# A change to a kernel

A Trainium2 kernel in raw Bass. Each change is traced through the code before it is run; then its result is given, and at the end why.

## The inputs

From the reference program:

~~~python
D_MODEL = 2048
BATCH = 1
SEQ = 256
DEPTH = 1
CHUNK = 64
Q_BLOCK = 128
HEAD_DIM = 128
N_HEADS = 4
BRANCH_W = N_HEADS * HEAD_DIM
N_BRANCH = 3
LEFT_CHUNKS = 8
BAND = (LEFT_CHUNKS + 1) * CHUNK
MAX_REL = 128
N_REL = 2 * MAX_REL + 1
QKVG_COLS = N_BRANCH * 4 * BRANCH_W
IN_COLS = QKVG_COLS + N_HEADS + N_BRANCH * D_MODEL
EPS = 1e-6
NEG = -1e30
CTX_LEN = 256
GRID_W = 64
N_DIR = 2
MIX_WIDTH = D_MODEL
GLA_HEADS = 4
GLA_WIDTH = MIX_WIDTH // 2
GLA_DV = GLA_WIDTH // GLA_HEADS
GLA_DK = GLA_DV // 2
GLA_LR = 16
GLA_NORMALIZER = 16.0
MLSTM_HEADS = 4
MLSTM_WIDTH = MIX_WIDTH - GLA_WIDTH
MLSTM_DV = MLSTM_WIDTH // MLSTM_HEADS
MLSTM_DK = MLSTM_DV // 2
D_FF = 128 * ((8 * D_MODEL // 3 + 127) // 128)
CONV_K = 3
PROJ_SIZES = (GLA_HEADS * GLA_DK, GLA_HEADS * GLA_DK, GLA_WIDTH, GLA_WIDTH, GLA_LR,
              MLSTM_HEADS * MLSTM_DK, MLSTM_HEADS * MLSTM_DK, MLSTM_WIDTH, MLSTM_WIDTH,
              N_DIR * 2 * MLSTM_HEADS)
PROJ_WIDTH = sum(PROJ_SIZES)
def setup_inputs(seed=0):
    out = dict(first_inputs(seed))
    for name, value in second_inputs(seed + 1).items():
        if name != "x":
            out[name + "_2"] = value
    return out
def setup_inputs(seed=0):
    import zlib
    import numpy as np
    out = dict(_drawn_inputs(seed))
    spreads = {}
    factors = {'norm_g': 5.242,
     'b_f': 51.096,
     'b_gate': 8.0,
     'qk_norm_g': 8.0,
     'b_mod_2': 18.256,
     'gla_g_norm_2': 26.152,
     'mlstm_g_norm_2': 200.0,
     'conv_b_2': 64.0,
     'ctx_2': 4.028,
     'c_ctx_2': 3.323,
     'g_norm1_2': 6.475,
     'g_norm2_2': 8.0,
     'gla_w_lr_2': 3.074,
     'gla_b_lr_2': 8.0}
    for name, (base, spread) in spreads.items():
        noise = np.random.default_rng([zlib.crc32(name.encode()), seed]).standard_normal(out[name].shape)
        drawn = base * np.exp(spread * noise) if base else spread * noise
        out[name] = __import__('jax').numpy.asarray(drawn.astype(out[name].dtype))
    for name, factor in factors.items():
        out[name] = (out[name] * factor).astype(out[name].dtype)
    return out
~~~

## The kernel

This version passes the check below. Parts that the changes do not touch are left out, as marked.

~~~python
import concourse.bass as bass
from concourse import mybir
import numpy as np
F32 = mybir.dt.float32
F32R = mybir.dt.float32r
I32 = mybir.dt.int32
ROOT_BITS = 0x5F3759DF
ALU = mybir.AluOpType
ACT = mybir.ActivationFunctionType
AX_X = mybir.AxisListType.X
P = 128
T = 256
RT = T // P
D = 2048
# ... lines 15 to 19 left out
HD = 128
HEADS = 4
BW = HEADS * HD
# ... lines 23 to 29 left out
FCH = FF // P
GDV = 256
# ... lines 32 to 34 left out
UPU = BW // P // UK
# ... lines 36 to 48 left out
B_GATE0, B_UP0, B_PAIRS, B_OUT, B_CTX, B_X, B_OUT2, B_FFN, B_DOWN = 12, 16, 20, 36, 40, 46, 58, 62, 84
# ... lines 50 to 81 left out
    return order, np.concatenate(parts, 1)
def level_constants():
    t = np.arange(P)
    row, col = t[:, None], t[None, :]
    sums, pairs = [], []
    for d in range(2):
        for size in (128, 64, 32, 16, 8, 4, 2):
            mid = col // size * size + size // 2
            if d == 0:
                m = np.where(col >= mid, (row >= mid) & (row <= col), (row > col) & (row < mid))
                pair = (row // size == col // size) & (row % size < size // 2) & (col % size >= size // 2)
            else:
                m = np.where(col < mid, (row >= col) & (row < mid), (row >= mid) & (row < col))
                pair = (row // size == col // size) & (row % size >= size // 2) & (col % size < size // 2)
            sums.append(m / NORMALIZER)
            pairs.append(pair)
        sums.append(np.zeros((P, P)))
        pairs.append(row == col)
    return np.concatenate(sums, 1).astype(np.float32), np.concatenate(pairs, 1).astype(np.float32)
CONST_AT, CONST = constants()
LSUM, LPAIR = level_constants()
LEVELS = 8
KB = 1024
GQ, GK, GV, GG, GLR, MQ, MK, MV, MO, MG = 0, 512, 1024, 2048, 3072, 3088, 3600, 4112, 5136, 6160
CTX_COLS = (MK, MV, MV + NBLK, GK, GV, GV + NBLK)
X_COLS = (MQ, MK, MV, MV + NBLK, GQ, GK, GV, GV + NBLK, MO, MO + NBLK, GG, GG + NBLK)
LR = 16
MODS = 24
MODC = 6 * D
PE_MODS = 8
SUMS = 8
SUM_W = 2 * NBLK
PAIR_SUMS = (2, 3)
def mod_places():
    after, loads, copies = {}, {}, {}
    places = [13 + 21 * m // 2 for m in range(PE_MODS)]
    for m, place in enumerate(places):
        after[place // 8, place % 8] = m
        copies[(place + 2) // 8, (place + 2) % 8 + 2] = m
        for i in range(BU):
            if m or i >= SLOTS:
                at = places[m - 1] + 7 + i if m else 8 + i - SLOTS
                loads.setdefault((at // 8, at % 8), []).append(BU * m + i)
# ... lines 125 to 131 stand in the diff
        for j, u in enumerate(at):
            ops.setdefault(((u - 2) // 8, (u - 2) % 8 + 2), []).append(16 * n + j)
            if j >= 4:
                fetched = at[j - 4] + 4
            elif n - 1 in first:
                fetched = max(first[n - 1][0] + (12 + j) * first[n - 1][1] // 16 + 4, start - 7 + j)
            else:
                fetched = start - 6 + j if n == 0 else 8 * B_OUT + j
            loads.setdefault((fetched // 8, fetched % 8), []).append(16 * n + j)
        folds[(at[-1] + 1) // 8, (at[-1] + 1) % 8] = n
        copies[(at[-1] + 1) // 8, (at[-1] + 1) % 8 + 2] = n
    return ops, loads, folds, copies
MOD_AFTER, MOD_LOADS, MOD_COPIES = mod_places()
SUM_OPS, SUM_LOADS, SUM_FOLDS, SUM_COPIES = sum_places()
class Count:
    def __init__(self, eng, sem):
        self.eng, self.sem, self.n, self.off = eng, sem, 0, 0
    def __call__(self, ins):
        self.n += 1
        ins.then_inc(self.sem, 1)
        self.eng.wait_ge(self.sem, self.n + self.off)
    def iteration(self, first, i):
        self.n, self.off = first, i
def build(nc, a):
    base = (nc.sbuf_base + 31) // 32 * 32
    def at(name, shape, dtype, kb):
        return nc.alloc_sbuf_tensor_at(name, shape, dtype, offset=base + int(kb * KB))
    raw = at("w_raw", [P, SLOTS, UK, NBLK], F32, 0)
    w_hi = at("w_hi", [P, SLOTS, UK, NBLK], F32R, 16)
    w_lo = at("w_lo", [P, SLOTS, UK, NBLK], F32R, 32)
    a_hi = at("a_hi", [P, KC, T], F32R, 48)
    a_lo = at("a_lo", [P, KC, T], F32R, 64)
    cst = at("cst", [P, CONST.shape[1]], F32, 80)
    cs = at("cs", [P, KC, 32], F32, 93.5)
    mrow = at("mrow", [P, NBLK], F32, 95.5)
    mraw = at("mraw", [P, BU, UK, NBLK], F32, 97.5)
    x_sb = at("x_sb", [P, RT, D], F32, 113.5)
    xn = at("xn", [P, RT, D], F32, 113.5)
    diag = at("diag", [P, RT, P], F32, 204.5)
    br = [at(f"br{i}", [P, RT, 4 * BW], F32, 129.5 + 16 * i) for i in range(2)]
    ys_hi = at("ys_hi", [P, NBR * HEADS, T], F32R, 161.5)
    ys_lo = at("ys_lo", [P, NBR * HEADS, T], F32R, 173.5)
# ... lines 174 to 203 left out
    wsm = at("wsm", [P, KC, 2 * LR], F32, 185.5)
# ... lines 205 to 209 left out
    la = at("la", [P, RT, 2, NBLK], F32, 189.5)
    glrT = at("glrT", [32, 2 * T], F32, 169.5)
    spd = at("spd", [P, 2, NBLK], F32, 171.5)
    kexp = [at("kexp0", [P, NBLK], F32, 175.5), at("kexp1", [P, NBLK], F32, 181.5)]
    wlr = at("wlr", [32, 2, NBLK], F32, 177.5)
# ... lines 215 to 219 left out
    sm = at("sm", [P, 4, 2 * LR], F32, 204)
# ... lines 221 to 254 left out
    ps = nc.alloc_psum_tensor("ps", [P, 4, NBLK], F32)
    pA, pB, pC, pD = (ps[:, i] for i in range(4))
# ... lines 257 to 263 left out
    def S(name):
        if name not in sems:
            sems[name] = nc.alloc_semaphore(name)
        return sems[name]
# ... lines 268 to 285 left out
    QKVG_COLS = NBR * 4 * BW
    GATE0 = QKVG_COLS + HEADS
    with nc.Block() as block:
        @block.sync
        def _(sp):
            def unit(q, slot, src):
                if not (isinstance(q, int) and q == 0):
                    sp.wait_ge(lo_done, 4 * q + slot + 1 - SLOTS)
                sp.dma_start(raw[:, slot, 0:src.shape[1], 0:src.shape[2]], src).then_inc(raw_in[slot], 16)
# ... lines 295 to 300 left out
            def sum_unit(n, j):
# ... lines 302 to 305 left out
                src = w_mod[:, j, bass.ds(PE_MODS * NBLK + n * SUM_W, SUM_W)]
                sp.dma_start(mraw[:, j % SLOTS].rearrange("p k c -> p (k c)"), src).then_inc(mod_in[j % SLOTS], 16)
# ... lines 308 to 375 left out
            for i, col in enumerate(CTX_COLS):
                units(w_in2, U_CTX // SLOTS + 2 * i, col, mod=fetches(B_CTX + i))
            for i, col in enumerate(X_COLS):
                units(w_in2, U_X // SLOTS + 2 * i, col, mod=fetches(B_X + i))
# ... lines 380 to 383 left out
            def ffn_units(q, f, n):
                for i in range(BU):
                    slot = i % SLOTS
                    sp.wait_ge(lo_done, 4 * q + i + 1 - SLOTS)
                    dst = raw[:, slot, :, 0:2 * n].rearrange("p k (s c) -> p k s c", s=2)
                    for s in range(2):
                        sp.dma_start(dst[:, :, s], w_up2[:, UK * i:UK * i + UK, s, bass.ds(f, n)]).then_inc(raw_in[slot], 16)
# ... lines 391 to 406 left out
        def _(pool):
# ... lines 408 to 430 left out
            pool.dma_start(wsm[:, :, 0:LR], w_in2[:, :, GLR:GLR + LR]).then_inc(S("wsm_in"), 16)
            pool.dma_start(wsm[:, :, LR:2 * LR], w_in2[:, :, MG:MG + LR]).then_inc(S("wsm_in"), 16)
            pool.dma_start(sx[:, 11, 0:LR], a["mlstm_b_gate_2"].rearrange("o d g h -> o (d g h)")[0].partition_broadcast(P)).then_inc(S("wsm_in"), 16)
            pool.dma_start(wlr[0:LR], a["gla_w_lr_2"].rearrange("o d r k -> r (o d) k")).then_inc(S("wlr_in"), 16)
            pool.dma_start(wlr[LR:LR + 1], a["gla_b_lr_2"]).then_inc(S("wlr_in"), 16)
# ... lines 436 to 465 left out
        def _(act):
# ... lines 467 to 483 left out
            def scaled_rows(dst, src, c):
                for rt in range(RT):
                    cols = slice(c * NBLK, (c + 1) * NBLK)
                    ins = act.activation(dst[:, rt, cols], src[:, rt, cols], ACT.Identity, scale=stat[:, 34 + rt:35 + rt])
                ins.then_inc(S("rows_set"), 1)
            def head(r, h, i):
                hh = HEADS * r + h
                src = br[r % 2]
                if i == (5 if hh == 0 else 4):
# ... lines 493 to 495 left out
                    act.activation(qkgT[:, 0], pA[:, 0:T], ACT.Copy if r == 2 else ACT.Identity, scale=qs)
                    act.activation(qkgT[:, 1], pA[:, T:2 * T], ACT.Copy if r == 2 else ACT.Identity,
                                   scale=ks).then_inc(S("h_qkT"), 1)
                if i == (6 if r < 2 else 5):
                    if r < 2:
                        act.wait_ge(S("h_mx"), 4 * r + h + 1)
                        for rt in range(RT):
                            n = P * (rt + 1)
                            ins = act.activation(probs[:, rt, 0:n], pC[:, rt * T:rt * T + n], ACT.Exp,
                                                 bias=stat[:, 16 + rt:17 + rt], accum_out=stat[:, 20 + rt:21 + rt])
                        ins.then_inc(S("h_exp"), 1)
                    else:
                        act.wait_ge(S("h_L"), hh + 1)
                        me(act.activation(zwork[:, 0], pC[:, 0:3 * P], ACT.Abs))
                        me(act.activation(zwork[:, 0], zwork[:, 0], ACT.Exp, scale=-1.0))
                        act.activation(zwork[:, 0], zwork[:, 0], ACT.Ln, bias=1.0).then_inc(S("h_sp"), 1)
                if i == 8 and r == 2:
                    act.wait_ge(S("h_R"), h + 1)
                    act.activation(probsT[:, :], pC[:, 0:3 * P], ACT.Exp).then_inc(S("h_PTs"), 1)
# ... lines 515 to 527 left out
            def forget_gates(B, i):
                if (B, i) == (2, 6):
                    act.wait_ge(S("f_val"), 1)
                    me(act.activation(fl[:, 3:5, 0:HEADS], fl[:, 1:3, 0:HEADS], ACT.Abs))
                    me(act.activation(fl[:, 3:5, 0:HEADS], fl[:, 3:5, 0:HEADS], ACT.Exp, scale=-1.0))
                    act.activation(fl[:, 3:5, 0:HEADS], fl[:, 3:5, 0:HEADS], ACT.Ln, bias=1.0).then_inc(S("f_sp"), 1)
            def bias_row(n, row_used):
                act.wait_ge(S("ones_set"), 1)
                act.wait_ge(brow_in, 16 * (n + 1))
                act.wait_ge(used, row_used)
                act.activation(brow[0:2, :], bsrc[:, :], ACT.Identity, scale=stat[0:2, 46:47]).then_inc(brow_hi, 1)
            for seg in range(4):
                for b in range(4):
                    B = 4 * seg + b
                    if seg == 3:
                        bias_row(b, U_GATE0 + BU * (b - 1) + 6)
                    for i in range(2, 10):
                        if B == 0:
                            turned("x", i - 2)
                        splits(2 * B, i, i + 1)
                        if seg:
                            head(seg - 1, b, i)
                        else:
                            forget_gates(B, i)
                    act.wait_ge(used, BU * (B + 1))
                    if seg < 3:
                        act.activation(br[seg % 2][:, :, b * BW:(b + 1) * BW], gemm_ps[:, B % 2],
                                       ACT.Silu if b == 3 else ACT.Copy).then_inc(evac_act, 1)
                    else:
                        act.activation(xn[:, :, b * NBLK:(b + 1) * NBLK], gemm_ps[:, B % 2],
                                       ACT.Sigmoid).then_inc(evac_act, 1)
            splits(U_UP0 // SLOTS, 2, UPU * DC + 2)
            with act.Fori(0, DC) as c:
                q = U_PAIRS // SLOTS + 2 * PAIR // SLOTS * c
                for j in range(2):
                    bias_row(DC + 2 * c + j, U_PAIRS + 2 * PAIR * c + (6 if j else 6 - PAIR))
                    splits(q, PAIR * j + 2, PAIR * j + BU + 2)
                    act.wait_ge(used, U_PAIRS + 2 * PAIR * c + PAIR * j + BU)
                    act.wait_ge(evac_dve, DC + 2 * c + j)
                    act.activation(sg[:], gemm_ps[:, 0], ACT.Sigmoid).then_inc(evac_act, 1)
                    splits(q, PAIR * j + BU + 2, PAIR * j + PAIR + 2)
            def sums(src, rt):
                act.activation(xn[:, rt], src[:, rt], ACT.Square, accum_out=stat[:, 32 + rt:33 + rt])
                if rt == RT - 1:
                    act.activation(stat[:, 40:41], gbias[:, 0:1], ACT.Copy).then_inc(S("n_ss"), 1)
            def squares_of(c, src, junk):
                for rt in range(RT):
                    at_col = 48 + DC * rt + c
                    ins = act.activation(junk(rt), src[:, rt, c * NBLK:(c + 1) * NBLK], ACT.Square, accum_out=stat[:, at_col:at_col + 1])
                me(ins)
            def sum_of_parts():
                for rt in range(RT):
# ... lines 580 to 589 stand in the diff
                        turned("merged", i - 2)
                    splits(U_OUT // SLOTS + 2 * c, i, i + 1)
                    if c == 1 and i in (4, 7):
                        if i == 4:
                            act.wait_ge(S("ctx_in"), 16)
                            act.wait_ge(evac_dve, 12)
                        sums(ctx_sb, (i - 4) // 3)
                    if c == 2 and i >= 6:
                        act.wait_ge(S("root_set"), 1)
                        scaled_rows(ctx_sb, ctx_sb, i - 6)
                    if c == DC - 1:
                        turned("ctx", i - 2)
            for cb in range(6):
                for i in range(2, 10):
                    splits(U_CTX // SLOTS + 2 * cb, i, i + 1)
                    if cb == 5:
                        turned("x1", i - 2)
                    if cb == 1 and i in (3, 6):
                        act.wait_ge(evac_dve, 16)
                        sums(xres, (i - 3) // 3)
                    if cb == 3 and i >= 6:
                        act.wait_ge(S("root_set"), 2)
                        scaled_rows(xn, xres, i - 6)
                act.wait_ge(used, U_CTX + BU * (cb + 1))
                dst = cm if cb < 3 else cg
                act.activation(dst[:, :, cb % 3 * NBLK:(cb % 3 + 1) * NBLK], gemm_ps[:, (B_CTX + cb) % 2], ACT.Copy).then_inc(evac_act, 1)
            pre = sx[:, 0:2].rearrange("p a b -> p (a b)").rearrange("p (t d g h) -> p t d g h", t=4, d=2, g=2)
            sp8 = sx[:, 2].rearrange("p (t d h) -> p t d h", t=4, d=2)
            def step(s):
                if s == 13:
                    act.wait_ge(S("m_pre"), 1)
                    for d in range(2):
                        ins = act.activation(sp8[:, :, d], pre[:, :, d, 1], ACT.Abs)
                    me(ins)
                    me(act.activation(sx[:, 2], sx[:, 2], ACT.Exp, scale=-1.0))
                    act.activation(sx[:, 2], sx[:, 2], ACT.Ln, bias=1.0).then_inc(S("m_sp"), 1)
# ... lines 626 to 637 stand in the diff
                    if m >= 2:
                        act.wait_ge(S("g_kend"), m - 1)
                    act.activation(kexp[m % 2][:, :], (pC, pA)[m % 2], ACT.Exp).then_inc(S("g_kexp"), 1)
                if 34 <= s < 62:
                    h, i = (s - 34) // 7, (s - 34) % 7 + 2
                    if i == 2:
                        act.wait_ge(S("m_T"), h + 1)
                        act.activation(mkT[:, :], pA, ACT.Copy, scale=SCALE).then_inc(S("m_kT"), 1)
                    if i in (5, 7):
                        act.wait_ge(S("m_arg"), 2 * h + (i == 7) + 1)
                        act.activation(mpT[:, :], mpT[:, :], ACT.Exp, scale=-1.0).then_inc(S("m_exp"), 1)
                    if i == 8:
                        act.wait_ge(S("m_num"), 2 * h + 2)
                        act.activation(sx[:, 7, 0:4], pC[:, 0:4], ACT.Abs).then_inc(S("m_den"), 1)
                if s == 62:
                    act.wait_ge(S("g_S"), 1)
                    act.activation(state[:, 0].rearrange("p h v -> p (h v)"), ps[:, 0:2].rearrange("p a b -> p (a b)"),
                                   ACT.Copy).then_inc(S("g_state"), 1)
                if 64 <= s <= 96:
                    gla_consume(s - 64)
                if 66 <= s < 70:
                    act.wait_ge(S("m_y"), HEADS)
                    head_squares(HEADS + s - 66, S("y_ss_m"))
                if s in (74, 82, 90, 99):
                    h = (74, 82, 90, 99).index(s)
                    act.wait_ge(S("g_y"), h + 1)
                    head_squares(h, S("y_ss"))
                if s in (73, 81, 89, 98):
                    h = (73, 81, 89, 98).index(s)
                    act.wait_ge(S("g_o"), 4 * h + 4)
                    act.activation(y[:, :, h * GDV:(h + 1) * GDV], pD.rearrange("p (r v) -> p r v", r=RT),
                                   ACT.Copy).then_inc(S("g_y"), 1)
            def head_squares(g, summed):
                for rt in range(RT):
                    me(act.activation(hsq[:, rt], y[:, rt, g * GDV:(g + 1) * GDV], ACT.Square,
                                      accum_out=sx[:, 8, 8 * rt + g:8 * rt + g + 1]))
                act.activation(stat[:, 40:41], gbias[:, 0:1], ACT.Copy).then_inc(summed, 1)
            turn = [0]
            def take():
                act.wait_ge(S("g_ps"), turn[0] + 1)
                turn[0] += 1
                return ps[:, (turn[0] - 1) % 2]
            def gla_consume(k):
# ... lines 681 to 686 left out
                if j == 0 and c == 0:
# ... lines 688 to 690 left out
                    act.activation(gqT[:, 0], bank[:, 0:T], ACT.Copy, scale=SCALE)
                    act.activation(gqT[:, 1], bank[:, T:2 * T], ACT.Copy).then_inc(S("g_free"), 1)
                if j == 0:
# ... lines 694 to 696 left out
                    act.activation(cr[:, c % 2], bank[:, 0:P], ACT.Exp)
                    act.activation(fq[:, gc % 2], bank[:, P:2 * P], ACT.Exp).then_inc(S("g_free"), 1)
# ... lines 699 to 701 left out
                act.activation(ek[:, k % 2].rearrange("p l t -> p (l t)"), bank, ACT.Exp).then_inc(S("g_free"), 1)
            for xb in range(12):
# ... lines 704 to 708 left out
                dst = (xm, xg, gates)[xb // 4][:, :, at_col:at_col + NBLK]
                if xb == 0:
                    act.wait_ge(S("x1_out"), 16)
                act.activation(dst, gemm_ps[:, (B_X + xb) % 2],
                               ACT.Copy if xb < 8 else ACT.Sigmoid if xb < 10 else ACT.Silu).then_inc(evac_act, 1)
            for c in range(DC):
                for i in range(2, 10):
# ... lines 716 to 724 left out
                    if 0 <= n < DC:
                        act.wait_ge(S("gt_ps"), n + 1)
                        act.activation(gtb[:, n * NBLK:(n + 1) * NBLK], pC, ACT.Copy, scale=-1.0).then_inc(S("gt_in"), 1)
# ... lines 728 to 730 left out
            def ffn_hook(b, i, par, start, finish):
# ... lines 732 to 737 left out
                if i == 6 and start:
                    act.wait_ge(S("f_T"), b)
                    src = pA[:, 0:start * T].rearrange("p (f y x) -> p f y x", f=start, y=4)
                    for f in range(start):
                        ins = act.activation(gp[:, f, 1:5, 1:65], src[:, f], ACT.Copy)
                    me(ins)
                    for f in range(start):
                        fc = (b - 1) * 2 + f
                        ins = act.activation(acc[:, f].rearrange("p (y x) -> p y x", y=4), gp[:, f, 0:4, 0:64], ACT.Identity,
                                             scale=cw[:, bass.ds(fc, 1)], bias=cw[:, bass.ds(9 * FCH + fc, 1)])
# ... lines 748 to 783 left out
            act.activation(gt2b[:, :], ps[:].rearrange("p a b -> p (a b)"), ACT.Copy, scale=-1.0).then_inc(S("gt_in"), 1)
# ... lines 785 to 794 left out
        def _(dve):
            me = Count(dve, S("dve_own"))
            def split(q, slot):
                dve.wait_ge(hi_done, 4 * q + slot + 1)
                dve.tensor_tensor(w_lo[:, slot], raw[:, slot], w_hi[:, slot].bitcast(F32), ALU.subtract).then_inc(lo_done, 1)
# ... lines 800 to 811 left out
            def turned(use, g, scale=None, bias=None):
# ... lines 813 to 816 left out
                bank = ps[:, g % 2]
                if scale is None:
                    dve.tensor_copy(tmpT[:, g % 2].rearrange("p a b -> p (a b)"), bank).then_inc(S("tr_val"), 1)
                else:
                    for k in range(UK):
                        kc = UK * g + k
                        b = bias[:, kc:kc + 1] if bias is not None else None
                        ins = dve.tensor_scalar(tmpT[:, g % 2, k], bank[:, k * T:(k + 1) * T], scale[:, kc:kc + 1], b,
                                                ALU.mult, ALU.add if bias is not None else ALU.bypass)
                    ins.then_inc(S("tr_val"), 1)
            def turned_rest(use, g):
                dve.wait_ge(S("tr_hi"), BU * tr_use[use] + g + 1)
                dve.tensor_tensor(a_lo[:, UK * g:UK * g + UK], tmpT[:, g % 2],
                                  a_hi[:, UK * g:UK * g + UK].bitcast(F32), ALU.subtract).then_inc(S("tr_lo"), 1)
# ... lines 831 to 838 left out
            def q_and_k(hh):
                h = hh % HEADS
                return br[hh // HEADS % 2][:, :, 0:2 * BW].rearrange("p r (t c) -> p r t c", t=2)[:, :, :, h * HD:(h + 1) * HD]
# ... lines 842 to 848 left out
            def head(r, h, i):
# ... lines 850 to 889 left out
                if i == 9:
# ... lines 891 to 895 left out
                    dve.tensor_tensor(ys_lo[:, hh], yT[:, :], ys_hi[:, hh].bitcast(F32), ALU.subtract).then_inc(S("h_ylo"), 1)
# ... lines 897 to 948 left out
            def forget_gates(B, i):
                if (B, i) == (3, 8):
                    dve.memset(ones[:, :].bitcast(F32), 1.0)
                    dve.memset(brow[:, :].bitcast(F32), 0.0)
                    dve.tensor_tensor(stat[0:2, 46:47], ident[0:2, 0:1], ident[0:2, 1:2], ALU.subtract).then_inc(S("ones_set"), 1)
# ... lines 954 to 960 left out
                if (B, i) == (2, 8):
                    dve.wait_ge(S("f_sp"), 1)
                    dve.scalar_tensor_tensor(out=fl[:, 5:7, 0:HEADS], in0=fl[:, 1:3, 0:HEADS], scalar=0.0,
                                             in1=fl[:, 3:5, 0:HEADS], op0=ALU.min, op1=ALU.subtract).then_inc(S("f_log"), 1)
# ... lines 965 to 1010 left out
            def mod_vectors(bank, cols, g, bias, parts=4):
# ... lines 1012 to 1018 left out
                me(dve.tensor_tensor(both, bias, both, ALU.add))
# ... lines 1020 to 1034 left out
                        if i == 2:
                            turned("merged", 0)
                        turned_rest("merged", i - 2)
                        if i < 9:
                            turned("merged", i - 1)
                    splits(U_OUT // SLOTS + 2 * c, i, i + 1)
                    modulation(B_OUT + c, i)
                    if c == 2 and i == 3:
                        dve.wait_ge(S("n_ss"), 2)
                        roots()
                    if c == 2 and i == 7:
                        modulation_vectors()
                    if c == DC - 1:
                        turned("ctx", i - 2, vec[:, 108:124], vec[:, 92:108])
                        turned_rest("ctx", i - 2)
                dve.wait_ge(used, U_OUT + BU * (c + 1))
                if c == 0:
                    dve.wait_ge(S("xres_in"), 16)
                xs = xres[:, :, c * NBLK:(c + 1) * NBLK]
                dve.tensor_tensor(xs, gemm_ps[:, c % 2], xs, ALU.add).then_inc(evac_dve, 1)
            def small_parts(n):
                dve.wait_ge(S("s_ps"), n + 1)
                dve.tensor_copy(zparts[:, :], pC[:, 0:T]).then_inc(S("s_parts"), 1)
            def small_sums(n):
                dve.wait_ge(S("s_tok"), n + 1)
                dve.tensor_copy(sm[:, 2 * n:2 * n + 2], pC[:, T:T + 64].rearrange("p (r c) -> p r c", r=RT)).then_inc(S("sm_in"), 1)
                dve.wait_ge(S("sm_in"), n + 1)
            for cb in range(6):
                for i in range(2, 10):
                    splits(U_CTX // SLOTS + 2 * cb, i, i + 1)
                    modulation(B_CTX + cb, i)
                    if cb == 5:
                        turned("x1", i - 2, vec[:, 76:92], vec[:, 60:76])
                        turned_rest("x1", i - 2)
                    if cb == 1 and i == 3:
                        small_parts(0)
                    if cb == 1 and i == 5:
                        small_sums(0)
                    if cb == 2 and i == 4:
                        dve.wait_ge(S("n_ss"), 3)
                        roots()
            pre_all = sx[:, 0:2].rearrange("p a b -> p (a b)")
            pre = pre_all.rearrange("p (t d g h) -> p t d g h", t=4, d=2, g=2)
# ... lines 1078 to 1083 stand in the diff
                if s == 12:
                    small_sums(1)
                    dve.wait_ge(S("wsm_in"), 48)
                    dve.tensor_tensor(pre_all.rearrange("p (t c) -> p t c", t=4), sm[:, :, LR:2 * LR],
                                      sx[:, 11:12, 0:LR].to_broadcast([P, 4, LR]), ALU.add).then_inc(S("m_pre"), 1)
                if s == 14:
                    dve.wait_ge(S("m_sp"), 1)
                    for d in range(2):
                        ins = dve.scalar_tensor_tensor(out=t8(3)[:, :, d], in0=pre[:, :, d, 1], scalar=0.0, in1=t8(2)[:, :, d],
                                                       op0=ALU.min, op1=ALU.subtract)
                    ins.then_inc(S("m_lf"), 1)
                if s == 16:
                    dve.wait_ge(S("m_F"), 1)
                    F = pC[:, P:P + 32].rearrange("p (t d h) -> p t d h", t=4, d=2)
                    for d in range(2):
                        for r, sign in ((0, NORMALIZER), (2, -NORMALIZER)):
                            dve.scalar_tensor_tensor(out=G8[:, r:r + 2, d], in0=F[:, r:r + 2, d], scalar=sign,
                                                     in1=pre[:, r:r + 2, d, 0], op0=ALU.mult, op1=ALU.add)
                    me(dve.tensor_scalar(FM, F[:, 2:4], NORMALIZER, None, ALU.mult))
                    dve.engine_nop().then_inc(S("m_G"), 1)
                if s == 17:
                    dve.wait_ge(S("m_GT"), 1)
                    me(dve.tensor_copy(grows[:, :], pA[0:8, :]))
                    me(dve.tensor_reduce(stat[0:8, 44:45], grows[:, 0:T], AX_X, ALU.max))
                    x = grows[:, T:2 * T]
                    dve.tensor_tensor_scan(mrows[:, 0], x, x, stat[0:8, 44:45], ALU.max, ALU.max)
                    me(dve.tensor_tensor_scan(mrows[:, 1, ::-1], x[:, ::-1], x[:, ::-1], stat[0:8, 44:45], ALU.max, ALU.max))
                    dve.engine_nop().then_inc(S("m_rows"), 1)
                if s == 19:
                    dve.wait_ge(S("m_MT"), 1)
                    M = pB[:, 0:32].rearrange("p (r w d h) -> p r w d h", r=RT, w=2, d=2)
                    for d in range(2):
                        ins = dve.tensor_tensor(FM[:, :, d], M[:, :, d, d], FM[:, :, d], ALU.add)
                    ins.then_inc(S("m_FM"), 1)
                if s == 20:
# ... lines 1119 to 1131 stand in the diff
                    dve.wait_ge(S("g_kexp"), m + 1)
                    dve.tensor_tensor(y[:, t, d * BW:(d + 1) * BW], kexp[m % 2][:, :], cg[:, t, 0:BW], ALU.mult).then_inc(S("g_kend"), 1)
                if 34 <= s < 62:
                    h, i = (s - 34) // 7, (s - 34) % 7 + 2
                    if i == 2:
                        dve.wait_ge(S("m_T"), h + 1)
                        dve.tensor_copy(mqT[:, :], pB[:, 0:T]).then_inc(S("m_qT"), 1)
                    if i in (4, 6):
                        d = i == 6
                        dve.wait_ge(S("m_QK"), h + 1)
                        if h or d:
                            dve.wait_ge(S("m_num"), 2 * h + d)
                        M = pC[:, d * T:(d + 1) * T]
                        for n, (t, lo, hi) in enumerate(tiles[d]):
                            at0 = 2 * P * n
                            ins = dve.tensor_scalar(mpT[:, at0:at0 + hi - lo], M[:, lo:hi], G8[:, t, d, h:h + 1], 0.0,
                                                    ALU.subtract, ALU.max)
                        ins.then_inc(S("m_arg"), 1)
                    if i in (5, 7):
                        d = i == 7
                        dve.wait_ge(S("m_exp"), 2 * h + d + 1)
                        qk = ps[:, 0:2].rearrange("p a b -> p (a b)")
                        for n, (t, lo, hi) in enumerate(tiles[d]):
                            at0 = 2 * P * n
                            dst = mpT[:, at0:at0 + hi - lo]
                            ins = dve.tensor_tensor(dst, qk[:, t * T + lo:t * T + hi], dst, ALU.mult)
                        me(ins)
                        a0, a1 = ((4, 6), (5, 6))[d]
                        for q in (a0, a1):
                            dst = mpT[:, q * P:(q + 1) * P]
                            ins = dve.tensor_tensor(dst, dst, C("le" if d else "ge"), ALU.mult)
                        ins.then_inc(S("m_s"), 1)
                    if i == 8:
                        dve.wait_ge(S("m_den"), h + 1)
                        dve.wait_ge(S("m_em"), 1)
                        em = t8(6, 2)
                        for d in range(2):
                            ins = dve.tensor_tensor(sx[:, 7, 4 + 2 * d:6 + 2 * d], sx[:, 7, 2 * d:2 * d + 2], em[:, :, d, h], ALU.max)
                        me(ins)
                        me(dve.reciprocal(sx[:, 10, 0:4], sx[:, 7, 4:8]))
                        for d in range(2):
                            for rt in range(RT):
                                dst = y[:, rt, D // 2 + h * GDV:D // 2 + (h + 1) * GDV]
                                src = (pD, pA)[d][:, rt * GDV:(rt + 1) * GDV]
                                r = sx[:, 10, 2 * d + rt:2 * d + rt + 1]
                                if d == 0:
                                    ins = dve.tensor_scalar(dst, src, r, None, ALU.mult)
                                else:
                                    ins = dve.scalar_tensor_tensor(out=dst, in0=src, scalar=r, in1=dst, op0=ALU.mult, op1=ALU.add)
# ... lines 1181 to 1183 left out
                if s == 62:
                    dve.wait_ge(S("g_S"), 1)
                    dve.tensor_copy(state[:, 1].rearrange("p h v -> p (h v)"), ps[:, 2:4].rearrange("p a b -> p (a b)")).then_inc(S("g_state"), 1)
# ... lines 1187 to 1246 left out
            for xb in range(12):
                for i in range(2, 10):
                    splits(U_X // SLOTS + 2 * xb, i, i + 1)
                    modulation(B_X + xb, i)
# ... lines 1251 to 1279 left out
            def ffn_hook(b, i, par, start, finish):
# ... lines 1281 to 1284 left out
                if i == 6 and finish:
                    dve.wait_ge(S("f_hi"), b - 1)
                    at_f = bass.ds((b - 2) * 2, finish)
                    dve.tensor_tensor(ft_lo[:, at_f], fv[:, 0:finish], ft_hi[:, at_f].bitcast(F32), ALU.subtract).then_inc(S("f_lo"), 1)
# ... lines 1289 to 1350 left out
        def _(pe):
# ... lines 1352 to 1412 left out
            def turn(use, src, by_diagonal, first, g):
# ... lines 1414 to 1422 left out
                for k in range(UK):
                    for rt in range(RT):
                        kc = UK * g + k
                        out = ps[:, g % 2, k * T + rt * P:k * T + (rt + 1) * P]
                        from_col = (kc + first) % KC * P
                        part = src[:, rt, from_col:from_col + P]
# ... lines 1429 to 1445 left out
            def head(r, h, u):
                hh = HEADS * r + h
                src = br[r % 2]
                qT, kT = qkgT[:, 0], qkgT[:, 1]
                if u == (2 if hh == 0 else 1):
# ... lines 1451 to 1456 left out
                    for rt in range(RT):
                        for t in range(2):
                            s = qkn[:, rt, t] if r < 2 else src[:, rt, t * BW + h * HD:t * BW + (h + 1) * HD]
                            pe.transpose(pA[:, t * T + rt * P:t * T + (rt + 1) * P], s, ident)
                        mm = pe.transpose(pB[:, rt * P:(rt + 1) * P], src[:, rt, 3 * BW + h * HD:3 * BW + (h + 1) * HD], ident)
# ... lines 1462 to 1504 left out
                if u == 6:
                    pe.wait_ge(S("h_PTs"), hh + 1)
                    pe.wait_ge(S("h_gT"), hh + 1)
                    v = src[:, :, 2 * BW + h * HD:2 * BW + (h + 1) * HD]
# ... lines 1509 to 1589 left out
                stacked(zparts).then_inc(S("s_tok"), 1)
            for cb in range(6):
                if cb < 2:
                    pe.wait_ge(evac_dve, 15 + cb)
                else:
                    pe.wait_ge(evac_act, 24 + cb - 1)
                def after(u):
                    modulation(B_CTX + cb, u)
                    if (cb, u) == (0, 7):
                        small_product(0)
                    if (cb, u) == (1, 1):
                        small_stack(0)
                product(U_CTX + BU * cb, 0, (B_CTX + cb) % 2, a_hi, a_lo, BU, after=after,
                        turned="ctx" if cb == 0 else None, turning_next=("x1", xn, False, 0) if cb == 5 else None)
            LF = sx[:, 3].rearrange("p (t d h) -> p t d h", t=4, d=2)
            LAc = lambda t, d: y[:, t, 2 * BW + d * BW:2 * BW + (d + 1) * BW]
            def step(s):
                if s == 7:
                    small_product(1)
                if s == 9:
                    small_stack(1)
                if s == 13:
                    pe.wait_ge(S("m_lf"), 1)
                    F = pC[:, P:P + 32].rearrange("p (t d h) -> p t d h", t=4, d=2)
                    for t, d, terms in ((0, 0, (("suf_ex", 0), ("all", 1))), (1, 0, (("suf_ex", 1),)),
                                        (0, 1, (("pre_ex", 0),)), (1, 1, (("all", 0), ("pre_ex", 1))),
                                        (2, 0, (("pre_in", 2),)), (3, 0, (("all", 2), ("pre_in", 3))),
                                        (2, 1, (("suf_in", 2), ("all", 3))), (3, 1, (("suf_in", 3),))):
                        for n, (name, t2) in enumerate(terms):
                            mm = pe.matmul(F[:, t, d], MT[name], LF[:, t2, d], start=(n == 0), stop=(n == len(terms) - 1))
                    mm.then_inc(S("m_F"), 1)
                if s == 15:
                    pe.wait_ge(S("m_G"), 1)
                    for t in range(4):
                        mm = pe.transpose(pA[0:8, t * P:(t + 1) * P], sx[:, 4, 8 * t:8 * t + 8], ident)
                    mm.then_inc(S("m_GT"), 1)
                if s == 17:
                    pe.wait_ge(S("m_rows"), 1)
                    for rt in range(RT):
                        for w in range(2):
                            mm = pe.transpose(pB[:, 16 * rt + 8 * w:16 * rt + 8 * w + 8], mrows[:, w, rt * P:(rt + 1) * P], ident[0:8, 0:8])
                    mm.then_inc(S("m_MT"), 1)
                if s == 18:
# ... lines 1633 to 1652 stand in the diff
                    terms = {(0, 0): (("suf_ex", 0), ("all", 1)), (1, 0): (("suf_ex", 1),),
                             (0, 1): (("pre_ex", 0),), (1, 1): (("all", 0), ("pre_ex", 1))}[t, d]
                    for n, (name, t2) in enumerate(terms):
                        mm = pe.matmul(bank, MT[name], LAc(t2, d), start=(n == 0), stop=(n == len(terms) - 1))
                    mm.then_inc(S("g_w"), 1)
                if 32 <= s < 60:
                    h, u = (s - 32) // 7, (s - 32) % 7
                    if u == 0:
                        if h:
                            pe.wait_ge(S("m_y"), h)
                        else:
                            pe.wait_ge(evac_act, 30 + 4)
                            pe.wait_ge(S("g_kexp"), 4)
                        for rt in range(RT):
                            pe.transpose(pA[:, rt * P:(rt + 1) * P], cm[:, rt, h * HD:(h + 1) * HD], ident)
                            pe.transpose(pA[:, T + rt * P:T + (rt + 1) * P], xm[:, rt, BW + h * HD:BW + (h + 1) * HD], ident)
                            mm = pe.transpose(pB[:, rt * P:(rt + 1) * P], xm[:, rt, h * HD:(h + 1) * HD], ident)
                        mm.then_inc(S("m_T"), 1)
                    if u == 2:
                        pe.wait_ge(S("m_kT"), h + 1)
                        pe.wait_ge(S("m_qT"), h + 1)
                        for t in range(4):
                            pe.matmul(ps[:, t // 2, t % 2 * T:(t % 2 + 1) * T], mkT[:, t * P:(t + 1) * P], mqT[:, :], start=True, stop=True)
                        for d in range(2):
                            r = 4 * d + h
                            mm = pe.matmul(pC[:, d * T:(d + 1) * T], C("sel", 8, r * P, P), mrows[:, d], start=True, stop=True)
                        mm.then_inc(S("m_QK"), 1)
                    if u in (4, 6):
                        d = u == 6
                        if h == 0 and d == 0:
                            pe.wait_ge(mod_evac, PE_MODS + SUMS)
                        pe.wait_ge(S("m_s"), 2 * h + d + 1)
                        num(h, int(d))
                if s == 60:
                    pe.wait_ge(S("m_y"), HEADS)
                    for d in range(2):
                        for h in range(HEADS):
                            out = ps[:, 2 * d + h // 2, h % 2 * GDV:(h % 2 + 1) * GDV]
                            for t in range(RT):
                                mm = pe.matmul(out, y[:, t, d * BW + h * HD:d * BW + (h + 1) * HD], cg[:, t, BW + h * GDV:BW + (h + 1) * GDV],
                                               start=(t == 0), stop=(t == 1))
                    mm.then_inc(S("g_S"), 1)
                if 62 <= s <= 94:
# ... lines 1696 to 1703 left out
            def num(h, d):
                v = [cm[:, 0, BW:], cm[:, 1, BW:], xm[:, 0, 2 * BW:], xm[:, 1, 2 * BW:]]
# ... lines 1706 to 1717 left out
            def give():
# ... lines 1719 to 1721 left out
                return ps[:, (pe_turn[0] - 1) % 2]
            def gla_fill(k):
# ... lines 1724 to 1732 left out
                if j == 0 and c == 0:
# ... lines 1734 to 1737 left out
                    for t in range(RT):
                        pe.transpose(bank[:, t * P:(t + 1) * P], xg[:, t, h * HD:(h + 1) * HD], ident)
                        mm = pe.transpose(bank[:, T + t * P:T + (t + 1) * P], xg[:, t, BW + h * HD:BW + (h + 1) * HD], ident)
                    mm.then_inc(S("g_ps"), 1)
                L = lambda t: la[:, t, d, h * HD:(h + 1) * HD]
# ... lines 1743 to 1763 left out
            def gla_out(gc):
                h, c = gc // 4, gc % 4
                d, rt = c // 2, c % 2
                v = lambda t: xg[:, t, 2 * BW + h * GDV:2 * BW + (h + 1) * GDV]
# ... lines 1768 to 1781 left out
            for xb in range(12):
                pe.wait_ge(evac_act, 30 + xb - 1)
                def after(u):
                    step(8 * xb + u)
                    modulation(B_X + xb, u)
                product(U_X + BU * xb, 0, (B_X + xb) % 2, a_hi, a_lo, BU, after=after,
# ... lines 1788 to 1844 left out
            for c in range(DC):
# ... lines 1846 to 1855 left out
                if c == 0:
                    pe.wait_ge(S("gtr2_in"), 32)
                    for n in range(DC):
                        mm = pe.matmul(ps[:, n], C("neg_all", 2), gtr2[:, n * NBLK:(n + 1) * NBLK], start=True, stop=True)
# ... lines 1860 to 1886 left out
~~~

## The check

Each version is built for the chip and then run in the instruction-level simulator with its race detector on. The run must end, and the outputs must be finite and agree with the reference within bounds. A version can fail by a data race, a semaphore race, a deadlock, NaN or inf, wrong values, a read of memory that it has not written, or a refusal by the build. The simulator fills memory that was never written with NaN and refuses most reads of bytes that still belong to an earlier tile.

## Change 1, to the kernel above

~~~diff
--- before.py
+++ after.py
@@ -125,7 +125,7 @@
     return after, loads, copies
 def sum_places():
     first = {0: (99, 12), 1: (113, 13), 4: (8 * B_OUT + 8, 16), 5: (8 * B_CTX + 2, 17),
-             6: (8 * B_CTX + 21, 17), 7: (8 * B_X + 0, 18)}
+             6: (8 * B_CTX + 21, 17), 7: (8 * B_X + 4, 18)}
     ops, loads, folds, copies = {}, {}, {}, {}
     for n, (start, width) in first.items():
         at = [start + j * width // 16 for j in range(16)]
@@ -580,10 +580,6 @@
                     ins = act.activation(stat[:, 56 + DC * rt:56 + DC * (rt + 1)], stat[:, 48 + DC * rt:48 + DC * (rt + 1)], ACT.Copy,
                                          accum_out=stat[:, 32 + rt:33 + rt])
                 ins.then_inc(S("n_ss"), 1)
-            def log_sigmoid_part(out, src):
-                me(act.activation(out, src, ACT.Abs))
-                me(act.activation(out, out, ACT.Exp, scale=-1.0))
-                return act.activation(out, out, ACT.Ln, bias=1.0)
             for c in range(DC):
                 for i in range(2, 10):
                     if c == 0:
@@ -626,12 +622,15 @@
                 if s == 20:
                     act.wait_ge(S("m_FM"), 1)
                     act.activation(sx[:, 6, 0:16], sx[:, 5, 0:16], ACT.Exp, scale=-1.0).then_inc(S("m_em"), 1)
-                if 22 <= s < 30:
-                    n = s - 22
-                    act.wait_ge(S("g_dec"), n + 1)
-                    if n >= 2:
-                        act.wait_ge(S("g_la"), n - 1)
-                    log_sigmoid_part(spd[:, n % 2], ps[:, n % 2]).then_inc(S("g_sp"), 1)
+                if s in (22, 24, 26, 28):
+                    t = (s - 22) // 2
+                    act.wait_ge(S("g_dec"), t + 1)
+                    if t:
+                        act.wait_ge(S("g_la"), t)
+                    act.activation(spd[:], ps[:, 0:2], ACT.Abs).then_inc(S("g_abs"), 1)
+                    act.wait_ge(S("g_abs"), t + 1)
+                    me(act.activation(spd[:], spd[:], ACT.Exp, scale=-1.0))
+                    act.activation(spd[:], spd[:], ACT.Ln, bias=1.0).then_inc(S("g_sp"), 1)
                 if 30 <= s < 34:
                     m = s - 30
                     act.wait_ge(S("g_w"), m + 1)
@@ -1078,6 +1077,8 @@
             t8 = lambda row, t=4: sx[:, row, 0:8 * t].rearrange("p (t d h) -> p t d h", t=t, d=2)
             G8, FM = t8(4), t8(5, 2)
             bc = lambda ap, n: ap.rearrange("p (o t) -> p o t", o=1).to_broadcast([P, n, P])
+            def decays(t):
+                return y[:, t, 2 * BW:4 * BW].rearrange("p (d c) -> p d c", d=2) if t < 2 else la[:, t - 2]
             def step(s):
                 if s == 10:
                     small_parts(1)
@@ -1119,13 +1120,15 @@
                     me(dve.memset(glrT[:, :], 1.0))
                     dve.wait_ge(S("g_glr"), 1)
                     dve.tensor_copy(glrT[0:LR, :], pA[0:LR, :]).then_inc(S("g_glrT"), 1)
-                if 23 <= s < 31:
-                    n = s - 23
-                    t, d = n // 2, n % 2
-                    dve.wait_ge(S("g_sp"), n + 1)
-                    dst = y[:, t, 2 * BW + d * BW:2 * BW + (d + 1) * BW] if t < 2 else la[:, t - 2, d]
-                    dve.scalar_tensor_tensor(out=dst, in0=ps[:, n % 2], scalar=0.0, in1=spd[:, n % 2],
-                                             op0=ALU.min, op1=ALU.subtract).then_inc(S("g_la"), 1)
+                if s in (22, 24, 26, 28):
+                    t = (s - 22) // 2
+                    dve.wait_ge(S("g_dec"), t + 1)
+                    dve.tensor_scalar(decays(t), ps[:, 0:2], 0.0, None, ALU.min).then_inc(S("g_min"), 1)
+                if s in (23, 25, 27, 29):
+                    t = (s - 23) // 2
+                    dve.wait_ge(S("g_min"), t + 1)
+                    dve.wait_ge(S("g_sp"), t + 1)
+                    dve.tensor_tensor(decays(t), decays(t), spd[:], ALU.subtract).then_inc(S("g_la"), 1)
                 if 31 <= s < 35:
                     m = s - 31
                     t, d = m // 2, m % 2
@@ -1633,20 +1636,25 @@
                     for t in range(4):
                         mm = pe.transpose(pA[0:LR, t * P:(t + 1) * P], sm[:, t, 0:LR], ident)
                     mm.then_inc(S("g_glr"), 1)
-                if 20 <= s < 28:
-                    n = s - 20
-                    if n == 0:
+                if s in (20, 22, 24, 26):
+                    t = (s - 20) // 2
+                    if t == 0:
                         pe.wait_ge(S("wlr_in"), 32)
                         pe.wait_ge(S("g_glrT"), 1)
                         pe.wait_ge(S("m_FM"), 1)
-                    if n >= 2:
-                        pe.wait_ge(S("g_la"), n - 1)
-                    t, d = n // 2, n % 2
-                    pe.matmul(ps[:, n % 2], glrT[0:LR + 1, t * P:(t + 1) * P], wlr[0:LR + 1, d], start=True, stop=True).then_inc(S("g_dec"), 1)
+                    else:
+                        pe.wait_ge(S("g_abs"), t)
+                        pe.wait_ge(S("g_min"), t)
+                    for d in range(2):
+                        mm = pe.matmul(ps[:, d], glrT[0:LR + 1, t * P:(t + 1) * P], wlr[0:LR + 1, d], start=True, stop=True)
+                    mm.then_inc(S("g_dec"), 1)
                 if 28 <= s < 32:
                     m = s - 28
                     t, d = m // 2, m % 2
-                    pe.wait_ge(S("g_la"), 8 if m % 2 else 6)
+                    pe.wait_ge(S("g_la"), RT)
+                    if m % 2:
+                        pe.wait_ge(S("g_abs"), 4)
+                        pe.wait_ge(S("g_min"), 4)
                     if m >= 2:
                         pe.wait_ge(S("g_kexp"), m - 1)
                     bank = (pC, pA)[m % 2]
~~~

### Trace

1. Hunks in order.
 - `sum_places`: the start of sum 7 moves from `8 * B_X + 0` to `8 * B_X + 4`. This moves its loads, operations, fold and copy.
 - `log_sigmoid_part` is removed from the ScalarE code.
 - ScalarE steps 22..29 become steps 22, 24, 26, 28. One Abs covers `ps[:, 0:2]` (pA and pB) into all of `spd`, with the new semaphore `g_abs`; Exp, Ln and `g_sp` follow.
 - VectorE gains `decays(t)`, a view of `y` or `la`.
 - VectorE steps 23..30 become a min at 22, 24, 26, 28 (reads pA and pB, increments `g_min`) and a subtract at 23, 25, 27, 29 (increments `g_la`).
 - TensorE steps 20..27 become pairs of matmuls at 20, 22, 24, 26, with one `g_dec` per pair. Steps 28..31 wait for `g_la` at RT = 2, plus `g_abs` and `g_min` at 4 on odd m.

2. Sum 7. B_X = 46, so the start is 372, and `at` runs 372, 373, 374, ... to 372 + 15*18//16 = 388. The fold is at 389, key (48, 5), step 21; the copy is at key (48, 7), step 23. Before, these were steps 17 and 19. Loads j = 0..3 come from max(357+, 365+j), giving 365..368. Load 4 is at 376, four after operation 0. The width is unchanged, so the spacing between a load and the operation that frees its slot is kept. All keys lie in blocks 45 to 48, which the context and X loops serve.

3. Does the later fold meet another user of its bank? The line `pe.wait_ge(mod_evac, PE_MODS + SUMS)` stands before the first `num`, at step 36, and `num` results are read from pD and pA. pA is already written by matmuls before that wait, which points to pD for the modulation. No printed line uses pD between steps 17 and 35. The sum's accumulator address is in omitted lines and is not judged.

4. Removed helper. `log_sigmoid_part` had two `me` waits, Abs to Exp and Exp to Ln. In the new code `act.wait_ge(S("g_abs"), t + 1)` replaces the first and `me(...)` keeps the second. The `Count` object numbers only its own increments, so one fewer per call is consistent.

5. Progress.
 - TensorE step 20 (t = 0) needs `m_FM` from VectorE step 19 and `g_glrT` from the GLR copy, printed just before the decay steps. It posts `g_dec` = 1.
 - ScalarE 22 and VectorE 22 then post `g_abs` = 1 and `g_min` = 1, and ScalarE posts `g_sp` = 1. VectorE 23 posts `g_la` = 1.
 - TensorE 22 waits for `g_abs` and `g_min` at 1 and posts `g_dec` = 2; ScalarE 24 waits for `g_la` at 1.
 - Middle trip t = 2: TensorE 24 needs 2 and 2, ScalarE 26 needs `g_dec` 3 and `g_la` 2.
 - Last trip: TensorE 26 needs 3 and 3, ScalarE 28 needs `g_dec` 4 and `g_la` 3, VectorE 29 ends with `g_la` = 4.
 The weight ring has four slots, so splits may run a few units ahead of TensorE; a TensorE step needs partners at most about the same step number. No cycle shows.

6. SBUF reuse. Abs of trip t overwrites `spd`; `act.wait_ge(S("g_la"), t)` orders that after the earlier subtract. The subtract reads `decays(t)` written by the min on the same engine; VectorE's DRAIN does not make such a read safe by itself, but `dve.wait_ge(S("g_min"), t + 1)` does.

7. The tail. At step 28, m = 0 reads `LAc` for tokens 0 and 1, which `g_la` ≥ 2 covers, and writes pC. At step 29, m = 1 writes pA and waits for both final readers through `g_abs` 4 and `g_min` 4. Tokens 2 and 3 in `la` are read from step 62 on. The old wait for 8 covered them; now `pe.wait_ge(S("m_y"), HEADS)` at step 60 follows VectorE work issued after step 29. Increments on a strict FIFO engine attach to the finished instruction, so that read has an order.

8. Legality. `ps[:, 0:2]`, `spd[:]`, `la[:, t - 2]` and the `y` view all have shape [128, 2, 512]. The min has one PSUM input and the subtract none. Each matmul fills one 2 KiB bank with `start=True`. A read across two banks by one instruction is allowed. The arithmetic stays min(x, 0) − ln(1 + exp(−|x|)).

9. PSUM banks between engines. Are the two new readers ordered?
 - ScalarE 22: `act.wait_ge(S("g_dec"), t + 1)`, then Abs reads `ps[:, 0:2]`.
 - VectorE 22: `dve.wait_ge(S("g_dec"), t + 1)`, then `tensor_scalar(decays(t), ps[:, 0:2], ...)`.
 Both wake on the same increment. Neither waits for the other: `g_abs` is waited on by ScalarE itself and TensorE, `g_min` by VectorE itself and TensorE. Each streams 1024 columns over all 128 partitions of pA, then pB, so the spans overlap.

10. The Trainium skill's PSUM page says ScalarE and VectorE on one bank and 32-partition quadrant together raise `PSUM_COLLISION`, a read against a read included, and that colliding readers mostly get wrong data. The removed code held the VectorE read behind `dve.wait_ge(S("g_sp"), n + 1)`, after ScalarE's Abs had finished with the bank. That wait now sits only before the subtract, which reads no PSUM.

11. Do other trips close it? For t = 1, ScalarE 24 additionally waits for `g_la` 1 from VectorE 23, and VectorE 24 follows that step in its own queue. Both then wait for `g_dec` 2 and start together again. The same holds for t = 2 and 3. Elsewhere the pair is kept apart: at step 62 ScalarE takes `ps[:, 0:2]` and VectorE `ps[:, 2:4]`; the mLSTM transposes give pA to one and pB to the other.

12. Weighing. Hang, `spd` reuse, bank overwrite by TensorE and the shortened `g_la` wait all close. What remains is an unordered ScalarE and VectorE access to pA and pB in each of four trips. The values would be right if such a pair of reads were tolerated, so the doubt is whether the check counts two reads as a conflict. By the documented bank rule the forecast is a PSUM bank conflict, first met at step 22.

Verdict before the run: it fails with a data race (chance of passing: 42 in 100).

### Result

The version failed with a data race.

~~~text
PsumBankConflict: PSUM bank conflict (core 0): Activation READ(ps) and the earlier DVE READ(ps) both use PSUM bank 4, partitions 0-31, and nothing orders them: the earlier instruction is DVE instruction #948 and engine Activation is only synchronized with DVE instructions through #945.
Prior Instruction I-7024 : DVE TensorScalarPtr wait:S[g_dec]>=1 out=[dt.float32@xn_59_set+1024:[[4096, 128], [1, 1024]]] in=[dt.float32@ps_set:[[2048, 128], [1, 1024]], 0] op0=AluOpType.min reverse0=False op1=AluOpType.bypass reverse1=False apply_transpose=False is_tensor_scalar_addr=False is_scalar_tensor_tensor=False is_tensor_tensor_scan=False negate_second_output=False  update:S[g_min]++1
Current Instruction I-3540 : ACT Activation wait:S[g_dec]>=1 out=[dt.float32@spd_97_set:[[1024, 128], [1, 1024]]] in=[dt.float32@ps_set:[[2048, 128], [1, 1024]], 0, 1, 0] func=ActivationFunctionType.Abs  update:S[g_abs]++1
~~~

## Trying a fix

Steps 9 to 11 of the trace found this fault. DVE instruction #948 is the first trip's min and I-3540 is the Abs. Both wait only for `g_dec` ≥ 1, and Activation knows DVE only through #945. The min must also wait for `g_abs`, in every trip.

~~~diff
--- before.py
+++ after.py
@@ -1124,4 +1124,5 @@
                     t = (s - 22) // 2
                     dve.wait_ge(S("g_dec"), t + 1)
+                    dve.wait_ge(S("g_abs"), t + 1)
                     dve.tensor_scalar(decays(t), ps[:, 0:2], 0.0, None, ALU.min).then_inc(S("g_min"), 1)
                 if s in (23, 25, 27, 29):
~~~

Each min now follows its trip's Abs, and the next Abs already waits for `g_la`, which comes after that min. The new wait pairs VectorE and ScalarE at the same step, as `m_den` does, and Abs needs only earlier VectorE work, so no cycle appears. The next `g_abs` increment is ordered after the wait. What remains is a second fault hidden behind the first, in left-out modulation or reused SBUF, which seems unlikely. Chance of passing: 84 in 100.

The patched version passed the check.

The run confirms that making each min follow its trip's Abs passes the check; the patched version was not run on a chip. The patch cures the fault. It gives up only the overlap of the two reads, and keeps one Abs and one min per pair of banks. The `g_dec` wait before the min is now implied by `g_abs`. The forecast's "Abs needs only earlier VectorE work" rests partly on left-out lines, as its view of the modulation does.

## Why change 1 failed

The rule is in the message and in the Trainium skill's PSUM page: two engines on one bank and 32-partition quadrant must be ordered, reads against reads included. Before the change the `g_sp` wait held VectorE's read behind the Abs.

By that page a chip is harmed when the reads overlap: ScalarE-read against VectorE-read raised the collision error on 20 of 20 executes. This kernel on a chip: not run.

The trace in hindsight. The forecast was right. Steps 9 and 10 decided it, and step 11 shows that the added `g_la` wait does not part the readers in later trips; the message covers only the first trip.

One sentence of step 2 is false, without harm: the spacing between a load and the operation that frees its slot is kept for loads 4 to 15 only. Loads 0 to 3 follow the last four operations of sum 6, which did not move, so their gap grows from 8 to 12.

Step 3 guesses the accumulator bank from left-out lines and says so. Step 11's "Elsewhere the pair is kept apart" and step 7's `m_y` increment also touch left-out lines. The result settles step 12's doubt: the check counts two reads as a conflict. The patched version passed, so no second fault that the check can see stood behind this one.

To carry over. When a change moves or removes a wait before a PSUM access, check that the accesses of any two different engines to one bank and quadrant are still ordered, even when both only read; two readers that only wait for the same producer semaphore are not ordered.
